# A change to a kernel

A Trainium2 kernel in Tile for eight cores. Each change is traced through the code before it is run; then its result is given, and at the end why.

## The inputs

From the reference program:

~~~python
D_MODEL = 1024
BATCH = 1
SEQ = 1024
DEPTH = 2
DEC_BATCH = 1
DEC_SEQ = 1024
PAST_LEN = 128
HEAD_DIM = 64
A_HEADS = 8
B_HEADS = 8
B_KV_HEADS = 2
A_WIDTH = A_HEADS * HEAD_DIM
B_WIDTH = B_HEADS * HEAD_DIM
B_KV_WIDTH = B_KV_HEADS * HEAD_DIM
MIX_WIDTH = A_WIDTH + B_WIDTH
ATTN_IN = 3 * A_WIDTH + B_WIDTH + 2 * B_KV_WIDTH + MIX_WIDTH
DILATED_PATTERNS = ((128, 1), (512, 4), (2048, 16))
ROPE_THETA = 500000.0
ROPE_DIM = HEAD_DIM // 4
AXIAL_THETA = 10000.0
GRID_W = 64
Q_BLOCK = 128
POOL_WINDOWS = (2, 4, 8, 16)
POOL_GROUPS = 4
POOL_WIDTH = D_MODEL
POOL_GROUP_DIM = POOL_WIDTH // POOL_GROUPS
NORM_EPS = 1e-6
NEG_INF = -1e30
kernel_name = 'hybrid_dilated_axial_pool_encoder'
_drawn_inputs = setup_float32
def setup_float32(seed: int = 0) -> dict:
    key = jax.random.key(0)
    ks = jax.random.split(key, 20)
    n_attn = (DEPTH + 1) // 2
    n_pool = DEPTH // 2
    f32 = jnp.float32
    nrm = lambda k, shp: jax.random.normal(k, shp, f32)
    return {
        'x_prompt': nrm(ks[0], (BATCH, SEQ, D_MODEL)),
        'x_sample': nrm(ks[1], (DEC_BATCH, DEC_SEQ, D_MODEL)),
        'c_prompt': nrm(ks[2], (BATCH, D_MODEL)),
        'c_sample': nrm(ks[3], (DEC_BATCH, D_MODEL)),
        'ada_w': nrm(ks[4], (DEPTH, D_MODEL, 3 * D_MODEL)) * (0.3 * D_MODEL ** -0.5),
        'ada_b': nrm(ks[5], (DEPTH, 3 * D_MODEL)) * 0.01,
        'pre_norm': 1.0 + 0.05 * nrm(ks[6], (DEPTH, D_MODEL)),
        'post_norm': 1.0 + 0.05 * nrm(ks[7], (DEPTH, D_MODEL)),
        'attn_w_in': nrm(ks[8], (n_attn, D_MODEL, ATTN_IN)) * D_MODEL ** -0.5,
        'attn_q_norm': 1.0 + 0.05 * nrm(ks[9], (n_attn, HEAD_DIM)),
        'attn_k_norm': 1.0 + 0.05 * nrm(ks[10], (n_attn, HEAD_DIM)),
        'attn_w_out': nrm(ks[11], (n_attn, MIX_WIDTH, D_MODEL)) * MIX_WIDTH ** -0.5,
        'pool_w_in': nrm(ks[12], (n_pool, D_MODEL, 2 * POOL_WIDTH)) * D_MODEL ** -0.5,
        'pool_w_grp': nrm(ks[13], (n_pool, POOL_GROUPS, POOL_GROUP_DIM, POOL_GROUP_DIM)) * POOL_GROUP_DIM ** -0.5,
        'pool_scale': 1.0 + 0.1 * nrm(ks[14], (n_pool, POOL_WIDTH)),
        'pool_w_out': nrm(ks[15], (n_pool, POOL_WIDTH, D_MODEL)) * POOL_WIDTH ** -0.5,
    }
def setup_float32(seed=0):
    import zlib
    import numpy as np
    out = dict(_drawn_inputs(seed))
    spreads = {}
    factors = {'ada_b': 3.244,
     'pre_norm': 3.012,
     'post_norm': 4.116,
     'attn_q_norm': 8.0,
     'attn_k_norm': 8.0,
     'pool_scale': 3.119}
    for name, (base, spread) in spreads.items():
        noise = np.random.default_rng([zlib.crc32(name.encode()), seed]).standard_normal(out[name].shape)
        drawn = base * np.exp(spread * noise) if base else spread * noise
        out[name] = __import__('jax').numpy.asarray(drawn.astype(out[name].dtype))
    for name, factor in factors.items():
        out[name] = (out[name] * factor).astype(out[name].dtype)
    return out
def setup_inputs():
    return {k: jnp.asarray(v).astype(jnp.bfloat16) for k, v in setup_float32(0).items()}
~~~

## The kernel

This version passes the check below. Parts that the changes do not touch are left out, as marked.

~~~python
import numpy as np
import concourse.bass as bass
from concourse import mybir
F32 = mybir.dt.float32
BF = mybir.dt.bfloat16
H16 = mybir.dt.float16
ACT = mybir.ActivationFunctionType
ALU = mybir.AluOpType
AX = mybir.AxisListType
ET = mybir.EngineType
GROUPS = [list(range(8))]
MESH = ("core_a", "core_b", "hbm")
# ... lines 13 to 20 left out
def _tables():
    t = np.arange(1024, dtype=np.float64)
    T = {}
# ... lines 24 to 62 left out
    on = np.kron(np.eye(2), np.ones((64, 64))) / 64.0
    ond = np.zeros((128, 128))
    ond[0:64] = 1 / 64.0
    ident = np.eye(128)
# ... lines 67 to 69 left out
    T["mh"] = _h(np.concatenate([ident, pa, pbd, dup_i, dup_p, on, ond, np.ones((128, 128)), onesH], 1))
    T["mb"] = _bf(np.concatenate([ident, ident * (-1.0 / 64)], 1))
    p = np.arange(128)[:, None]
    cc = np.arange(256)[None, :]
    nat = (cc - p >= 0) & (cc - p <= 128)
    NEG = -60000.0
    mult = []
    for b in range(2):
        d = 128 * b + p - cc
        mult.append((np.abs(d) <= 64).astype(int) + (d % 4 == 0))
    mult = np.stack(mult, 1)
    lg = np.where(mult == 0, NEG, np.where(mult == 2, np.log(2.0), 0.0))
    mx = np.where(mult == 0, NEG, 0.0)
    nm = np.where(nat, 0.0, NEG)
    T["mk"] = _h(np.concatenate([nm, lg.reshape(128, 512), mx.reshape(128, 512)], 1))
    pc = np.zeros((8, 128, 530))
    for r in range(8):
        tt = 128 * r + np.arange(128)
        for g, w in enumerate((1, 2, 4, 8)):
            cnt = np.clip(tt + w, 0, 1024) - np.clip(tt - w, 0, 1024)
            pc[r, :, 128 * g:128 * g + 128] = 1.0 / cnt
        m = np.ones(16)
        if r == 0:
            m[0:8] = 0
        if r == 7:
            m[8:16] = 0
        pc[r, :, 512:528] = m
        pc[r, :, 528] = 1.0 - r // 4
        pc[r, :, 529] = r // 4
    T["pc"] = _h(pc)
    return T
# ... lines 101 to 107 stand in the diff
        es.enter_context(nc.allow_non_contiguous_dma("small vectors"))
        es.enter_context(nc.allow_low_precision("fp16/bf16 operands"))
        W = es.enter_context(tc.sbuf_pool(name="w", bufs=1))
        PS = es.enter_context(tc.psum_pool(name="ps", bufs=1))
# ... lines 112 to 129 stand in the diff
        wsrc = ins["attn_w_in"][0].rearrange("(k p) n -> p k n", p=128)
        x0 = [W.tile([128, 1024], BF, name=f"x0_{s}") for s in range(2)]
# ... lines 132 to 137 stand in the diff
            src = (ins["x_prompt"] if s == 0 else ins["x_sample"])[0].rearrange("(i p) n -> p i n", p=128)
            def wl(ct, col, n=128, o=0):
                nc.sync.dma_start(out=win[:, :, ct, o:o + n], in_=wsrc[:, :, col:col + n])
            for q in range(4):
                nc.sync.dma_start(out=xb[:, 2 * q:2 * q + 2, :], in_=src[:, 2 * q:2 * q + 2, :])
# ... lines 143 to 175 stand in the diff
        permA, permB, dupI, dupP = (mh[:, 128 * i:128 * i + 128] for i in range(1, 5))
        onesB, onesD, ones = (mh[:, 128 * i:128 * i + 128] for i in range(5, 8))
        onesH = [mh[:, 1024 + 0:1024 + 64]]
        identb = mb[:, 0:128]
        nident = mb[:, 128:256]
        small = W.tile([128, 64], F32, name="small")
        mhalf = small[:, 0:8]
        nc.vector.memset(small[:, 0:8], -0.5)
        epst = small[:, 8:9]
        nc.vector.memset(epst, 1e-6)
        scs = W.tile([128, 8, 2], BF, name="scs")
        tnh = W.tile([128, 8, 2], F32, name="tnh")
        nc.scalar.activation(tnh[:], cT[:], ACT.Tanh, scale=0.5)
        sc2 = W.tile([128, 8, 2], F32, name="sc2")
# ... lines 190 to 211 stand in the diff
        xT = E.tile([128, 8, 1024], H16, name="xT", tag="big2")
        S1 = es.enter_context(tc.sbuf_pool(name="scr", bufs=2))
        def rstd_of(dst, ss, n, rows=128):
            nc.gpsimd.tensor_scalar(out=dst, in0=ss, scalar1=1.0 / 1024, scalar2=1e-6, op0=ALU.mult, op1=ALU.add)
            nc.gpsimd.tensor_tensor(out=dst, in0=dst, in1=mhalf[0:rows, 0:n], op=ALU.pow)
        for i in range(8):
            scr = S1.tile([128, 1024], BF, name="scr")
# ... lines 219 to 225 stand in the diff
                nc.vector.tensor_copy(xT[:, :, 128 * i:128 * i + 128], pt[:])
            else:
                nc.scalar.copy(xT[:, :, 128 * i:128 * i + 128], pt[:])
        pwsrc = ins["pool_w_in"][0].rearrange("(k p) n -> p k n", p=128)
        pwout = E.tile([128, 8, 1024], BF, name="pwout", tag="big0")
        nc.sync.dma_start(out=pwout[:], in_=ins["pool_w_out"][0].rearrange("(k p) n -> p k n", p=128))
        pwinu = E.tile([128, 8, 1024], BF, name="pwinu", tag="big1")
# ... lines 233 to 239 stand in the diff
            nc.vector.tensor_scalar(out=tp[:], in0=m0v[:, lo:lo + 8, 0], scalar1=bias, scalar2=sel[:, 0:1], op0=ALU.add, op1=ALU.mult)
            tq = W.tile([128, 8], F32, name=f"pickq{lo}")
            nc.vector.tensor_scalar(out=tq[:], in0=m0v[:, lo:lo + 8, 1], scalar1=bias, scalar2=sel[:, 1:2], op0=ALU.add, op1=ALU.mult)
            nc.vector.tensor_tensor(out=dst, in0=tp[:], in1=tq[:], op=ALU.add)
        selF = W.tile([128, 2], F32, name="selF")
        nc.vector.tensor_copy(selF[:], sel)
        sel = selF[:]
        zcol = W.tile([128, 2], F32, name="zcol")
        nc.vector.memset(zcol[:, 0:1], 0.0)
        nc.vector.memset(zcol[:, 1:2], 1.0)
        pick(sh0[:], 0, zcol[:, 0:1])
        pick(a0[:], 8, zcol[:, 1:2])
        nc.vector.tensor_tensor(out=a0[:], in0=a0[:], in1=vecs[:, 0, :], op=ALU.mult)
        hT = E.tile([128, 8, 1024], H16, name="hT", tag="big3")
        for k in range(8):
            nc.vector.tensor_scalar(out=hT[:, k, :], in0=xT[:, k, :], scalar1=a0[:, k:k + 1], scalar2=sh0[:, k:k + 1],
# ... lines 256 to 262 stand in the diff
                for k in range(8):
                    nc.tensor.matmul(o[:, 512 * hf:512 * hf + 512], lhsT=win[:, k, ct, :], rhs=hT[:, k, 512 * hf:512 * hf + 512],
                                     start=(k == 0), stop=(k == 7))
# ... lines 266 to 447 stand in the diff
            nc.vector.tensor_copy(y[g][:, 1:8, 0:8], y[g][:, 0:7, 128:136])
            nc.vector.tensor_copy(y[g][:, 0:7, 136:144], y[g][:, 1:8, 8:16])
# ... lines 450 to 456 stand in the diff
                    st = pst(f"stB{h}{k}{hf}")
                    nc.tensor.matmul(st[:], lhsT=kBa[:, 128 * k:128 * k + 128], rhs=qBa[h][:, 512 * hf:512 * hf + 512], start=True, stop=True)
# ... lines 459 to 492 stand in the diff
                        lo, hi, c0 = nat_range(i)
                        n = hi - lo
                        nc.tensor.matmul(st[:, q, c0:c0 + n], lhsT=ident, rhs=maskN[:, c0:c0 + n], start=True, stop=False, skip_group_check=True)
                        nc.tensor.matmul(st[:, q, c0:c0 + n], lhsT=kAa[h][:, 128 * i:128 * i + 128], rhs=qAa[h][:, lo:hi], start=False, stop=True, skip_group_check=True)
# ... lines 497 to 503 stand in the diff
                pf, sf = p[:].rearrange("p a b -> p (a b)"), st[:].rearrange("p a b -> p (a b)")
                nc.scalar.activation(pf[:, lo_:hi_], sf[:, lo_:hi_], ACT.Exp)
                for q in range(2):
                    if u < 4:
                        i = 2 * u + q
                        lo, hi, c0 = nat_range(i)
                        for bank in range(2):
                            a, b = max(lo, 512 * bank), min(hi, 512 * bank + 512)
                            if a < b:
                                pv(o[:, a:b], vnA[h][:, i, :], p[:, q, c0 + a - lo:c0 + b - lo], bank)
                    else:
# ... lines 515 to 549 stand in the diff
            c = cnt[0]
            cnt[0] += 2
            scr = S1.tile([128, 1024], BF, name="scr")
            nc.scalar.activation(scr[0:rows, :], m[0:rows, :], ACT.Square, accum_out=stat[0:rows, c:c + 1])
            rstd_of(stat[0:rows, c + 1:c + 2], stat[0:rows, c:c + 1], 1, rows)
            t = S2.tile([128, 1024], F32, name="rest")
            nc.vector.scalar_tensor_tensor(out=t[0:rows, :], in0=m[0:rows, :], scalar=stat[0:rows, c + 1:c + 2], in1=gb, op0=ALU.mult, op1=ALU.mult)
            nc.vector.tensor_tensor(out=xout, in0=t[0:rows, :], in1=xin, op=ALU.add)
        def norm1(x1, rows, nm):
            c = cnt[0]
            cnt[0] += 2
            scr = S1.tile([128, 1024], BF, name="scr")
            nc.scalar.activation(scr[0:rows, :], x1, ACT.Square, accum_out=stat[0:rows, c:c + 1])
            rstd_of(stat[0:rows, c + 1:c + 2], stat[0:rows, c:c + 1], 1, rows)
            xo = R.tile([128, 1024], H16, name="xn1" + nm)
            nc.vector.tensor_scalar(out=xo[0:rows, :], in0=x1, scalar1=stat[0:rows, c + 1:c + 2], scalar2=None, op0=ALU.mult)
            return xo
        hT1 = [R.tile([128, 8, NT], H16, name=f"hT1_{s}") for s in range(2)]
        mH = po("mH")
        yh = R.tile([128, 8, 64], BF, name="yh")
# ... lines 570 to 574 left out
        for hf in range(2):
            for kt in range(8):
                nc.tensor.matmul(mH[0:64, 512 * hf:512 * hf + 512], lhsT=yh[:, kt, :], rhs=wout[:, kt, 512 * hf:512 * hf + 512],
                                 start=(kt == 0), stop=(kt == 7))
        x1h = R.tile([64, 1024], F32, name="x1h")
        residual(mH, 64, GbH[:], x0h[:], x1h[:], "h")
        xnh = norm1(x1h[:], 64, "h")
        ph = pst("ph", (128, 8, 64), H16)
        for k in range(8):
            nc.tensor.transpose(ph[:, k, :], xnh[0:64, 128 * k:128 * k + 128], ident[0:64, 0:64])
        for s in range(2):
            for e, c0 in ((0, 0), (8, 136)):
                th_ = S2.tile([128, 8, 8], F32, name="thh")
                nc.vector.tensor_tensor(out=th_[:], in0=ph[:, :, 48 * s + e:48 * s + e + 8], in1=a1[:, s, :].unsqueeze(2).to_broadcast([128, 8, 8]), op=ALU.mult)
                nc.vector.tensor_tensor(out=hT1[s][:, :, c0:c0 + 8], in0=th_[:], in1=s1[:, s, :].unsqueeze(2).to_broadcast([128, 8, 8]), op=ALU.add)
        x1 = [R.tile([128, 1024], F32, name=f"x1_{s}") for s in range(2)]
        for s in range(2):
# ... lines 592 to 599 left out
            pt = pst(f"pt1{s}", (128, 8, 128), H16)
# ... lines 601 to 609 left out
        fin = [E.tile([128, 8, 1024], BF, name=f"fin{s}", tag=("big3", "big1")[s]) for s in range(1)]
        for s in range(2):
# ... lines 612 to 622 left out
            og = po(f"og{s}")
# ... lines 624 to 627 left out
            th = S2.tile([128, 1024], BF, name="th")
# ... lines 629 to 658 left out
            if s:
                fin.append(E.tile([128, 8, 1024], BF, name="fin1", tag="big1"))
            fo = R.tile([128, 1024], BF, name=f"fo{s}")
            residual(m, 128, Gb[:, 1, s, :], x1[s][:], fo[:], f"f{s}")
            with tc.collective(replica_groups=GROUPS, shared_outs=[fin[s][:]], sems=1) as cc:
                inc = cc.remote_dma_broadcast_einops(fin[s][:], fo[:], remote_sem=cc.sems[0], repeat="R p n -> S p R n")
                cc.wait_inc(cc.sems[0], inc, acquire=[fin[s][:]])
            nc.sync.dma_start(out=outs[s][0].rearrange("(r p) n -> p r n", p=128), in_=fin[s][:])
~~~

## The check

Each version is built for the chip and then run in the instruction-level simulator with its race detector on. The run must end, and the outputs must be finite and agree with the reference within bounds. A version can fail by a data race, a semaphore race, a deadlock, NaN or inf, wrong values, a read of memory that it has not written, or a refusal by the build. The simulator fills memory that was never written with NaN and refuses most reads of bytes that still belong to an earlier tile. Tile gives a tile its slot at its first write; tiles of one tag take their slots in the order in which the code first writes them, while other ready work may be reordered; a deadlock over slots is found when the kernel is built.

## Change 1, to the kernel above

~~~diff
--- before.py
+++ after.py
@@ -101,7 +101,6 @@
 def kernel(tc, ins, outs):
     nc = tc.nc
     T = {k: nc.inline_tensor(v, name="tb_" + k) for k, v in _tables().items()}
-    pid = nc.partition_id(engines=[ET.SP])
     import contextlib
     es = contextlib.ExitStack()
     with es:
@@ -112,18 +111,17 @@
         def po(name):
             return PS.tile([128, 1024], F32, name=name, tag="o", bufs=2)
         def pst(name, shape=(128, 512), dt=F32):
-            return PS.tile(list(shape), dt, name=name, tag="st", bufs=4)
+            return PS.tile(list(shape), dt, name=name, tag="st", bufs=2)
+        def pmx(name, shape=(128, 512), dt=F32):
+            return PS.tile(list(shape), dt, name=name, tag="mx", bufs=2)
         cT = W.tile([128, 8, 2], BF, name="cT")
         nc.sync.dma_start(out=cT[:, :, 0], in_=ins["c_prompt"][0].rearrange("(p k) -> p k", k=8))
         nc.sync.dma_start(out=cT[:, :, 1], in_=ins["c_sample"][0].rearrange("(p k) -> p k", k=8))
         E = es.enter_context(tc.sbuf_pool(name="early", bufs=1))
-        adaw = [E.tile([128, 8, 384], BF, name="adaw0", tag="adaw"), None]
-        nc.sync.dma_start(out=adaw[0][:], in_=ins["ada_w"][0].rearrange("(p k) n -> p k n", k=8))
-        adab = W.tile([128, 2, 3], BF, name="adab")
+        adaw = E.tile([128, 2, 8, 384], BF, name="adaw", tag="big3")
         for l in range(2):
-            nc.sync.dma_start(out=adab[:, l, :], in_=ins["ada_b"][l].rearrange("(c p) -> p c", p=128))
+            nc.sync.dma_start(out=adaw[:, l], in_=ins["ada_w"][l].rearrange("(p k) n -> p k n", k=8))
         mh = W.tile([128, 8 * 128 + 64], H16, name="mh")
-        nc.sync.dma_start(out=mh[:], in_=T["mh"][:])
         mb = W.tile([128, 256], BF, name="mb")
         xb = E.tile([128, 8, 1024], BF, name="xb", tag="big0")
         win = W.tile([128, 8, 7, 128], BF, name="win")
@@ -132,6 +130,17 @@
         x0h = W.tile([64, 1024], BF, name="x0h")
         nc.vector.memset(x0h[:], 0.0)
         QB, KV, QA, KA, VA, GA, GB = range(7)
+        rope = W.tile([128, 4, 1024], H16, name="rope")
+        adab = W.tile([128, 2, 3], BF, name="adab")
+        vecs = W.tile([128, 5, 8], BF, name="vecs")
+        gn = W.tile([128, 2], BF, name="gn")
+        pc = W.tile([128, 530], H16, name="pc")
+        nc.scalar.dma_start(out=mh[:], in_=T["mh"][:])
+        for l in range(2):
+            nc.scalar.dma_start(out=adab[:, l, :], in_=ins["ada_b"][l].rearrange("(c p) -> p c", p=128))
+        for i, (k, l) in enumerate((("pre_norm", 0), ("pre_norm", 1), ("post_norm", 0), ("post_norm", 1), ("pool_scale", 0))):
+            if i == 0:
+                nc.scalar.dma_start(out=vecs[:, i, :], in_=ins[k][l].rearrange("(k p) -> p k", p=128))
         for arm in tc.SwitchCoreId([ET.SP], n=128):
             r = arm.logical % 8
             s, j = r // 4, r % 4
@@ -143,33 +152,31 @@
             wl(QB, 1536 + 128 * j)
             wl(KV, 2048 + 64 * (j // 2), 64, 0)
             wl(KV, 2176 + 64 * (j // 2), 64, 64)
+            for i, k in enumerate(("cB", "sB")):
+                nc.sync.dma_start(out=rope[:, i, :], in_=T[k][:])
+            nc.sync.dma_start(out=mb[:], in_=T["mb"][:])
+            nc.sync.dma_start(out=pc[:], in_=T["pc"][r])
+            for o in (0, 64):
+                nc.sync.dma_start(out=gn[o:o + 64, 0:1], in_=ins["attn_q_norm"][0].rearrange("(p o) -> p o", o=1))
+            nc.sync.dma_start(out=gn[0:64, 1:2], in_=ins["attn_k_norm"][0].rearrange("(p o) -> p o", o=1))
             wl(QA, 128 * j)
             wl(KA, 512 + 128 * j)
+            for i, k in enumerate(("cA", "sA")):
+                nc.sync.dma_start(out=rope[:, 2 + i, :], in_=T[k][:])
+            wl(GB, 2304 + 512 + 128 * j)
             wl(VA, 1024 + 128 * j)
             wl(GA, 2304 + 128 * j)
-            wl(GB, 2304 + 512 + 128 * j)
             for q, xx in enumerate((ins["x_prompt"], ins["x_sample"])):
                 a = max(128 * r - 8, 0)
                 b = min(128 * r + 128, 1016)
                 nc.sync.dma_start(out=x0h[48 * q:48 * q + 8, :], in_=xx[0, a:a + 8, :])
                 nc.sync.dma_start(out=x0h[48 * q + 8:48 * q + 16, :], in_=xx[0, b:b + 8, :])
-        rope = W.tile([128, 4, 1024], H16, name="rope")
-        for i, k in enumerate(("cB", "sB", "cA", "sA")):
-            nc.sync.dma_start(out=rope[:, i, :], in_=T[k][:])
-        nc.sync.dma_start(out=mb[:], in_=T["mb"][:])
+                nc.sync.dma_start(out=x0[q][:], in_=xx[0, 128 * r:128 * r + 128, :])
         mk = W.tile([128, 1280], H16, name="mk")
         nc.sync.dma_start(out=mk[:], in_=T["mk"][:])
-        pc = W.tile([128, 530], H16, name="pc")
-        nc.sync.dma_start(out=pc[:], in_=T["pc"][bass.ds(pid, 1), :, :].rearrange("a p n -> (a p) n"))
-        vecs = W.tile([128, 5, 8], BF, name="vecs")
         for i, (k, l) in enumerate((("pre_norm", 0), ("pre_norm", 1), ("post_norm", 0), ("post_norm", 1), ("pool_scale", 0))):
-            nc.sync.dma_start(out=vecs[:, i, :], in_=ins[k][l].rearrange("(k p) -> p k", p=128))
-        gn = W.tile([128, 2], BF, name="gn")
-        for o in (0, 64):
-            nc.sync.dma_start(out=gn[o:o + 64, 0:1], in_=ins["attn_q_norm"][0].rearrange("(p o) -> p o", o=1))
-            nc.sync.dma_start(out=gn[o:o + 64, 1:2], in_=ins["attn_k_norm"][0].rearrange("(p o) -> p o", o=1))
-        for s, k in enumerate(("x_prompt", "x_sample")):
-            nc.sync.dma_start(out=x0[s][:], in_=ins[k][0][bass.ds(pid * 128, 128), :])
+            if i > 0:
+                nc.sync.dma_start(out=vecs[:, i, :], in_=ins[k][l].rearrange("(k p) -> p k", p=128))
         wgrp = W.tile([128, 4, 2, 256], BF, name="wgrp")
         nc.sync.dma_start(out=wgrp[:], in_=ins["pool_w_grp"][0].rearrange("g (k p) n -> p g k n", p=128))
         ident = mh[:, 0:128]
@@ -190,22 +197,23 @@
         nc.vector.scalar_tensor_tensor(out=sc2[:], in0=tnh[:], scalar=1.0, in1=cT[:], op0=ALU.add, op1=ALU.mult)
         scf = W.tile([128, 8, 2], H16, name="scf")
         nc.vector.tensor_scalar(out=scf[:], in0=sc2[:], scalar1=0.5, scalar2=None, op0=ALU.mult)
-        modl = [W.tile([128, 3, 2], F32, name=f"modl{l}") for l in range(2)]
-        moda = [W.tile([128, 8, 3, 2], F32, name=f"moda{l}") for l in range(2)]
-        def ada(l):
-            pm = pst(f"pm{l}", (128, 3, 2))
+        nc.scalar.preload_act_table_set("natural_log_exp_and_others")
+        modl = W.tile([128, 2, 6], F32, name="modl")
+        moda = W.tile([128, 8, 2, 6], F32, name="moda")
+        pm = pst("pm", (128, 2, 3, 2))
+        for l in range(2):
             for ct in range(3):
                 for k in range(8):
-                    nc.tensor.matmul(pm[:, ct, :], lhsT=adaw[l][:, k, 128 * ct:128 * ct + 128], rhs=scf[:, k, :],
+                    nc.tensor.matmul(pm[:, l, ct, :], lhsT=adaw[:, l, k, 128 * ct:128 * ct + 128], rhs=scf[:, k, :],
                                      start=(k == 0), stop=(k == 7))
-            nc.vector.tensor_tensor(out=modl[l][:], in0=pm[:], in1=adab[:, l, :].unsqueeze(2).to_broadcast([128, 3, 2]), op=ALU.add)
-            with tc.collective(replica_groups=GROUPS, shared_outs=[moda[l][:]], sems=1) as cc:
-                inc = cc.remote_dma_broadcast_einops(moda[l][:], modl[l][:], remote_sem=cc.sems[0],
-                                                     repeat="R p c s -> S p R c s")
-                cc.wait_inc(cc.sems[0], inc, acquire=[moda[l][:]])
-        ada(0)
-        adaw[1] = E.tile([128, 8, 384], BF, name="adaw1", tag="adaw")
-        nc.sync.dma_start(out=adaw[1][:], in_=ins["ada_w"][1].rearrange("(p k) n -> p k n", k=8))
+        nc.vector.tensor_tensor(out=modl[:].rearrange("p l (c s) -> p (l c) s", s=2), in0=pm[:].rearrange("p l c s -> p (l c) s"),
+                                in1=adab[:].rearrange("p l c -> p (l c)").unsqueeze(2).to_broadcast([128, 6, 2]), op=ALU.add)
+        with tc.collective(replica_groups=GROUPS, shared_outs=[moda[:]], sems=1) as cc:
+            inc = cc.remote_dma_broadcast_einops(moda[:], modl[:], remote_sem=cc.sems[0], repeat="R p l c -> S p R l c")
+            cc.wait_inc(cc.sems[0], inc, acquire=[moda[:]])
+        modv = W.tile([128, 2, 24, 2], F32, name="modv")
+        def unpack(l, eng):
+            eng.tensor_copy(modv[:, l].rearrange("p (r c) s -> p r (c s)", c=3), moda[:, :, l, :])
         ssx = W.tile([128, 8], F32, name="ssx")
         rsx = W.tile([128, 8], F32, name="rsx")
         xn = E.tile([128, 8, 1024], H16, name="xn", tag="big1")
@@ -219,7 +227,7 @@
             nc.scalar.activation(scr[:], xb[:, i, :], ACT.Square, accum_out=ssx[:, i:i + 1])
             rstd_of(rsx[:, i:i + 1], ssx[:, i:i + 1], 1)
             nc.vector.tensor_scalar(out=xn[:, i, :], in0=xb[:, i, :], scalar1=rsx[:, i:i + 1], scalar2=None, op0=ALU.mult)
-            pt = pst(f"pt{i}", (128, 8, 128), H16)
+            pt = (pst, pmx)[i % 2](f"pt{i}", (128, 8, 128), H16)
             for k in range(8):
                 nc.tensor.transpose(pt[:, k, :], xn[:, i, 128 * k:128 * k + 128], ident)
             if i % 2:
@@ -233,7 +241,8 @@
         nc.sync.dma_start(out=pwinu[:], in_=pwsrc[:, :, 0:1024])
         a0 = W.tile([128, 8], F32, name="a0")
         sh0 = W.tile([128, 8], F32, name="sh0")
-        m0v = moda[0][:].rearrange("p r c s -> p (r c) s")
+        unpack(0, nc.vector)
+        m0v = modv[:, 0]
         sel = pc[:, 528:530]
         def pick(dst, lo, bias):
             tp = W.tile([128, 8], F32, name=f"pick{lo}")
@@ -256,7 +265,6 @@
                                     op0=ALU.mult, op1=ALU.add)
         pwing = E.tile([128, 8, 1024], BF, name="pwing", tag="big2")
         nc.sync.dma_start(out=pwing[:], in_=pwsrc[:, :, 1024:2048])
-        ada(1)
         def proj(ct):
             o = po(f"pj{ct}")
             for hf in range(2):
@@ -266,182 +274,120 @@
             return o
         gs = W.tile([128, 2], F32, name="gs")
         nc.vector.tensor_scalar(out=gs[:, 0:1], in0=gn[:, 0:1], scalar1=0.125, scalar2=None, op0=ALU.mult)
-        nc.vector.tensor_copy(gs[:, 1:2], gn[:, 1:2])
+        nc.vector.tensor_copy(gs[0:64, 1:2], gn[0:64, 1:2])
         es2 = contextlib.ExitStack()
         A = es2.enter_context(tc.sbuf_pool(name="attn", bufs=1))
         S2 = es2.enter_context(tc.sbuf_pool(name="scr2", bufs=2))
-        def rope_finish(base, perm_lhsT, base_lhsT, nk, ci, out, rstd, nm):
-            for hf in range(2):
-                sl = slice(512 * hf, 512 * hf + 512)
-                pp = pst(f"pp{nm}{hf}")
-                nc.tensor.matmul(pp[:], lhsT=perm_lhsT, rhs=base[0:nk, sl], start=True, stop=True)
-                t1 = S2.tile([128, 512], H16, name="rt1")
-                nc.vector.tensor_tensor(out=t1[:], in0=pp[:], in1=rope[:, ci + 1, sl], op=ALU.mult)
-                t2 = S2.tile([128, 512], H16, name="rt2")
-                if base_lhsT is None:
-                    nc.vector.tensor_tensor(out=t2[:], in0=base[:, sl], in1=rope[:, ci, sl], op=ALU.mult)
-                else:
-                    pi = pst(f"pi{nm}{hf}")
-                    nc.tensor.matmul(pi[:], lhsT=base_lhsT, rhs=base[0:nk, sl], start=True, stop=True)
-                    nc.vector.tensor_tensor(out=t2[:], in0=pi[:], in1=rope[:, ci, sl], op=ALU.mult)
-                if rstd is None:
-                    nc.vector.tensor_tensor(out=out[:, sl], in0=t1[:], in1=t2[:], op=ALU.add)
-                else:
-                    t3 = S2.tile([128, 512], H16, name="rt3")
-                    nc.vector.tensor_tensor(out=t3[:], in0=t1[:], in1=t2[:], op=ALU.add)
-                    nc.vector.tensor_tensor(out=out[:, sl], in0=t3[:], in1=rstd[:, sl], op=ALU.mult)
-        def rstd_cols(o, np_, lhsT, nm):
-            sq = S1.tile([128, 1024], BF, name="sq" + nm, tag="scr")
-            r = A.tile([128, 1024], H16, name="rs" + nm)
-            nc.scalar.activation(sq[0:np_, :], o[0:np_, :], ACT.Square)
-            for hf in range(2):
-                sl = slice(512 * hf, 512 * hf + 512)
-                pq = pst(f"pq{nm}{hf}")
-                nc.tensor.matmul(pq[:], lhsT=lhsT, rhs=sq[0:np_, sl], start=True, stop=True)
-                ln = S2.tile([128, 512], F32, name="ln", tag="f5", bufs=4)
-                nc.scalar.activation(ln[:], pq[:], ACT.Ln, bias=epst)
-                nc.scalar.activation(r[:, sl], ln[:], ACT.Exp, scale=-0.5)
-            return r
-        oqb = proj(QB)
-        qg = A.tile([128, 1024], H16, name="qg", tag="base", bufs=2)
-        nc.scalar.activation(qg[:], oqb[:], ACT.Copy, scale=gs[:, 0:1])
-        rq = rstd_cols(oqb, 128, onesB, "q")
-        okv = proj(KV)
-        kg = A.tile([128, 1024], H16, name="kg", tag="base", bufs=2)
-        nc.scalar.activation(kg[0:64, :], okv[0:64, :], ACT.Copy, scale=gs[0:64, 1:2])
-        vTB = A.tile([128, 1024], BF, name="vTB")
-        nc.scalar.copy(vTB[64:128, :], okv[64:128, :])
-        rk = rstd_cols(okv, 64, onesD[0:64, :], "k")
-        qB = A.tile([128, 1024], H16, name="qB")
-        rope_finish(qg, permB, None, 128, 0, qB, rq[:], "qb")
-        kB = A.tile([128, 1024], H16, name="kB")
-        rope_finish(kg, dupP[0:64, :], dupI[0:64, :], 64, 0, kB, rk[:], "kb")
-        def augs(src, h, dt, nm, kval=None):
-            a = A.tile([65, 1024], dt, name=nm)
-            nc.vector.tensor_copy(a[0:64, :], src[64 * h:64 * h + 64, :])
-            if kval is not None:
-                nc.gpsimd.memset(a[64:65, :], kval)
-            return a
-        kBa = augs(kB, 0, H16, "kBa", 64.0)
-        qBa = [augs(qB, h, H16, f"qBa{h}") for h in range(2)]
+        SP_ = es2.enter_context(tc.sbuf_pool(name="p", bufs=4))
+        def aug(nm, val):
+            t = A.tile([65, 1024], H16, name=nm)
+            nc.gpsimd.memset(t[64:65, :], val)
+            return t
+        kBa = aug("kBa", 64.0)
+        qBa = [aug(f"qBa{h}", 0.0) for h in range(2)]
+        kAa = [aug(f"kAa{h}", 64.0) for h in range(2)]
+        qAa = [aug(f"qAa{h}", 0.0) for h in range(2)]
         mzB = A.tile([128, 2, 8, 65], BF, name="mzB")
         nc.gpsimd.memset(mzB[:], 0.0)
         mzA = A.tile([128, 2, 16, 65], BF, name="mzA")
         nc.gpsimd.memset(mzA[:], 0.0)
         mxp = A.tile([128, 2, 8, 2], F32, name="mxp")
-        def smaxB(i):
-            for kh in range(2):
-                ss = [pst(f"sb{i}{kh}{h}") for h in range(2)]
-                for h in range(2):
+        def rope_finish(base, perm, nk, ci, outs_, rstd, nm, eng):
+            for hf in range(2):
+                sl = slice(512 * hf, 512 * hf + 512)
+                pp = pst(f"pp{nm}{hf}")
+                nc.tensor.matmul(pp[0:nk, :], lhsT=perm[0:nk, 0:nk], rhs=base[0:nk, sl], start=True, stop=True)
+                t2 = S2.tile([128, 512], H16, name="rt2")
+                eng.tensor_tensor(out=t2[0:nk, :], in0=base[0:nk, sl], in1=rope[0:nk, ci, sl], op=ALU.mult)
+                t1 = S2.tile([128, 512], H16, name="rt1")
+                nc.vector.tensor_tensor(out=t1[0:nk, :], in0=pp[0:nk, :], in1=rope[0:nk, ci + 1, sl], op=ALU.mult)
+                if rstd is None:
+                    x, y_, op = t1, t2, ALU.add
+                else:
+                    t3 = S2.tile([128, 512], H16, name="rt3")
+                    nc.vector.tensor_tensor(out=t3[0:nk, :], in0=t1[0:nk, :], in1=t2[0:nk, :], op=ALU.add)
+                    x, y_, op = t3, None, ALU.mult
+                for h, o in enumerate(outs_):
                     hs = slice(64 * h, 64 * h + 64)
-                    nc.tensor.matmul(ss[h][:], lhsT=qB[hs, 128 * i:128 * i + 128], rhs=kB[hs, 512 * kh:512 * kh + 512],
-                                     start=True, stop=True)
-                for h in range(2):
-                    nc.vector.tensor_reduce(out=mxp[:, h, i, kh:kh + 1], in_=ss[h][:], axis=AX.X, op=ALU.max)
+                    i1 = y_[hs, :] if rstd is None else rstd[hs, sl]
+                    nc.vector.tensor_tensor(out=o[0:64, sl], in0=x[hs, :], in1=i1, op=op)
+        def rstd_cols(o, np_, lhsT, nm):
+            sq = S1.tile([128, 1024], BF, name="sq" + nm, tag="scr")
+            r = A.tile([128, 1024], H16, name="rs" + nm)
+            nc.scalar.activation(sq[0:np_, :], o[0:np_, :], ACT.Square)
+            for hf in range(2):
+                sl = slice(512 * hf, 512 * hf + 512)
+                pq = pmx(f"pq{nm}{hf}")
+                nc.tensor.matmul(pq[0:np_, :], lhsT=lhsT, rhs=sq[0:np_, sl], start=True, stop=True)
+                ln = S2.tile([128, 512], F32, name="ln", tag="f5", bufs=4)
+                nc.scalar.activation(ln[0:np_, :], pq[0:np_, :], ACT.Ln, bias=epst[0:np_, :])
+                nc.scalar.activation(r[0:np_, sl], ln[0:np_, :], ACT.Exp, scale=-0.5)
+            return r
+        oqb = proj(QB)
+        rq = rstd_cols(oqb, 128, onesB, "q")
+        qg = A.tile([128, 1024], H16, name="qg", tag="base", bufs=2)
+        nc.vector.tensor_scalar(out=qg[:], in0=oqb[:], scalar1=gs[:, 0:1], scalar2=None, op0=ALU.mult)
+        okv = proj(KV)
+        rk = rstd_cols(okv, 64, onesB[0:64, 0:64], "k")
+        kg = A.tile([128, 1024], H16, name="kg", tag="base", bufs=2)
+        nc.vector.tensor_scalar(out=kg[0:64, :], in0=okv[0:64, :], scalar1=gs[0:64, 1:2], scalar2=None, op0=ALU.mult)
+        vTB = A.tile([128, 1024], BF, name="vTB")
+        nc.scalar.copy(vTB[64:128, :], okv[64:128, :])
+        rope_finish(qg, permB, 128, 0, qBa, rq, "qb", nc.vector)
+        rope_finish(kg, permB, 64, 0, [kBa], rk, "kb", nc.vector)
+        def smaxB(h):
+            for i in range(8):
+                for kh in range(2):
+                    ss = pmx(f"sb{h}{i}{kh}")
+                    nc.tensor.matmul(ss[:], lhsT=qBa[h][:, 128 * i:128 * i + 128], rhs=kBa[:, 512 * kh:512 * kh + 512], start=True, stop=True)
+                    nc.vector.tensor_reduce(out=mxp[:, h, i, kh:kh + 1], in_=ss[:], axis=AX.X, op=ALU.max)
+            nc.vector.tensor_tensor(out=mzB[:, h, :, 64], in0=mxp[:, h, :, 0], in1=mxp[:, h, :, 1], op=ALU.max)
+            for hf in range(2):
+                pr = pmx(f"prB{h}{hf}")
+                for c in range(4):
+                    nc.tensor.matmul(pr[0:65, 128 * c:128 * c + 128], lhsT=mzB[:, h, 4 * hf + c, :], rhs=nident, start=True, stop=True)
+                nc.scalar.copy(qBa[h][64:65, 512 * hf:512 * hf + 512], pr[64:65, :])
+        smaxB(0)
         oqa = proj(QA)
         qa0 = A.tile([128, 1024], H16, name="qa0", tag="base", bufs=2)
         nc.scalar.mul(qa0[:], oqa[:], 0.125)
-        qA = A.tile([128, 1024], H16, name="qA")
-        rope_finish(qa0, permA, None, 128, 2, qA, None, "qa")
         oka = proj(KA)
         ka0 = A.tile([128, 1024], H16, name="ka0", tag="base", bufs=2)
         nc.scalar.copy(ka0[:], oka[:])
-        kA = A.tile([128, 1024], H16, name="kA")
-        rope_finish(ka0, permA, None, 128, 2, kA, None, "ka")
-        kAa = [augs(kA, h, H16, f"kAa{h}", 64.0) for h in range(2)]
-        qAa = [augs(qA, h, H16, f"qAa{h}") for h in range(2)]
-        for i in range(4):
-            smaxB(i)
-        ova = proj(VA)
-        vTA = A.tile([128, 1024], BF, name="vTA")
-        nc.scalar.copy(vTA[:], ova[:])
-        for i in range(4, 8):
-            smaxB(i)
-        sg = []
-        for ct, nm in ((GA, "a"), (GB, "b")):
-            og = proj(ct)
-            th = S2.tile([128, 1024], BF, name="th")
-            nc.scalar.activation(th[:], og[:], ACT.Tanh, scale=0.5)
-            g = A.tile([128, 1024], BF, name="sg" + nm)
-            nc.vector.scalar_tensor_tensor(out=g[:], in0=th[:], scalar=1.0, in1=og[:], op0=ALU.add, op1=ALU.mult)
-            sg.append(g)
-        wout = E.tile([128, 8, 1024], BF, name="wout", tag="big3")
-        nc.sync.dma_start(out=wout[:], in_=ins["attn_w_out"][0].rearrange("(k p) n -> p k n", p=128))
         vnA = [A.tile([128, 8, 128], BF, name=f"vnA{h}") for h in range(2)]
         vcA = [A.tile([128, 8, 128], BF, name=f"vcA{h}") for h in range(2)]
         vB = [A.tile([128, 8, 128], BF, name=f"vB{h}") for h in range(2)]
         for h in range(2):
             o1 = 64 * (1 - h)
-            for t in (vnA[h], vcA[h], vB[h]):
+            for t in (vB[h], vnA[h], vcA[h]):
                 nc.gpsimd.memset(t[:, :, o1:o1 + 64], 1.0)
-        pvb = pst("pvb", (128, 8, 64), BF)
+        pvb = pmx("pvb", (128, 8, 64), BF)
         for i in range(8):
             nc.tensor.transpose(pvb[:, i, :], vTB[64:128, 128 * i:128 * i + 128], identb[64:128, 64:128])
         for h in range(2):
-            nc.vector.tensor_copy(vB[h][:, :, 64 * h:64 * h + 64], pvb[:])
-        pvn = pst("pvn", (128, 8, 128), BF)
-        for i in range(8):
-            nc.tensor.transpose(pvn[:, i, :], vTA[:, 128 * i:128 * i + 128], identb)
-        for h in range(2):
-            nc.vector.tensor_copy(vnA[h][:, :, 64 * h:64 * h + 64], pvn[:, :, 64 * h:64 * h + 64])
-        pvc = pst("pvc", (128, 8, 128), BF)
-        vTAc = vTA[:].rearrange("p (t r) -> p r t", r=4)
-        for r in range(4):
-            for b in range(2):
-                nc.tensor.transpose(pvc[:, 2 * r + b, :], vTAc[:, r, 128 * b:128 * b + 128], identb)
-        for h in range(2):
-            nc.vector.tensor_copy(vcA[h][:, :, 64 * h:64 * h + 64], pvc[:, :, 64 * h:64 * h + 64])
-        nc.vector.tensor_tensor(out=mzB[:, :, :, 64], in0=mxp[:, :, :, 0], in1=mxp[:, :, :, 1], op=ALU.max)
-        for h in range(2):
-            for hf in range(2):
-                pr = pst(f"prB{h}{hf}")
-                for c in range(4):
-                    nc.tensor.matmul(pr[0:65, 128 * c:128 * c + 128], lhsT=mzB[:, h, 4 * hf + c, :], rhs=nident, start=True, stop=True)
-                nc.scalar.copy(qBa[h][64:65, 512 * hf:512 * hf + 512], pr[64:65, :])
-        qAc = qA[:].rearrange("p (t r) -> p r t", r=4)
-        kAc = kA[:].rearrange("p (t r) -> p r t", r=4)
-        maskN = mk[:, 0:256]
-        maskL = mk[:, 256:768].rearrange("p (b c) -> p b c", b=2)
-        maskX = mk[:, 768:1280].rearrange("p (b c) -> p b c", b=2)
-        def nat_range(i):
-            lo = max(128 * i - 64, 0)
-            hi = min(128 * i + 192, 1024)
-            return lo, hi, lo - (128 * i - 64)
-        def smaxA(u):
-            ss = [pst(f"sa{u}{h}", (128, 2, 256)) for h in range(2)]
-            info = []
-            for q in range(2):
-                idx = 2 * u + q
-                for h in range(2):
-                    hs = slice(64 * h, 64 * h + 64)
-                    if idx < 8:
-                        lo, hi, o = nat_range(idx)
-                        n = hi - lo
-                        l, rr, msk = qA[hs, 128 * idx:128 * idx + 128], kA[hs, lo:hi], maskN[:, o:o + n]
-                    else:
-                        r, b = (idx - 8) // 2, (idx - 8) % 2
-                        n = 256
-                        l, rr, msk = qAc[hs, r, 128 * b:128 * b + 128], kAc[hs, r, :], maskX[:, b, :]
-                    nc.tensor.matmul(ss[h][:, q, 0:n], lhsT=l, rhs=rr, start=True, stop=True)
-                    info.append((h, q, n, msk, idx))
-            for h, q, n, msk, idx in info:
-                sc = S2.tile([128, 256], BF, name="sascr")
-                nc.vector.tensor_tensor_reduce(out=sc[:, 0:n], in0=ss[h][:, q, 0:n], in1=msk, op0=ALU.add, op1=ALU.max,
-                                               scale=1.0, scalar=-1e30, accum_out=mzA[:, h, idx, 64:65])
-        SP_ = es2.enter_context(tc.sbuf_pool(name="p", bufs=4))
+            nc.scalar.copy(vB[h][:, :, 64 * h:64 * h + 64], pvb[:])
         y = [A.tile([128, 8, NT], BF, name=f"y{g}") for g in range(2)]
         ya = [W.tile([128, 8, NT], BF, name=f"ya{g}") for g in range(2)]
         for g in range(2):
             nc.gpsimd.memset(y[g][:, 0, 0:8], 0.0)
             nc.gpsimd.memset(y[g][:, 7, 136:144], 0.0)
+        sg = [None, None]
+        def gate(g, ct, nm):
+            og = proj(ct)
+            th = S1.tile([128, 1024], BF, name="th", tag="scr")
+            nc.scalar.activation(th[:], og[:], ACT.Tanh, scale=0.5)
+            sg[g] = A.tile([128, 1024], BF, name="sg" + nm)
+            nc.vector.scalar_tensor_tensor(out=sg[g][:], in0=th[:], scalar=1.0, in1=og[:], op0=ALU.add, op1=ALU.mult)
         def normalise(o, h, g):
             vs, ds = slice(64 * h, 64 * h + 64), slice(64 * (1 - h), 64 * (1 - h) + 64)
             for hf in range(2):
                 sl = slice(512 * hf, 512 * hf + 512)
-                rd = S2.tile([128, 512], F32, name="rd", tag="f5", bufs=4)
-                nc.vector.reciprocal(rd[vs, :], o[ds, sl])
+                ln = S2.tile([128, 512], F32, name="lnd", tag="f5", bufs=4)
+                nc.scalar.activation(ln[vs, :], o[ds, sl], ACT.Ln)
+                rd = S2.tile([128, 512], BF, name="rd", tag="rd", bufs=4)
+                nc.scalar.activation(rd[vs, :], ln[vs, :], ACT.Exp, scale=-1.0)
                 rg = S2.tile([128, 512], F32, name="rg", tag="f5", bufs=4)
-                nc.gpsimd.tensor_tensor(out=rg[vs, :], in0=rd[vs, :], in1=sg[g][vs, sl], op=ALU.mult)
+                nc.vector.tensor_tensor(out=rg[vs, :], in0=rd[vs, :], in1=sg[g][vs, sl], op=ALU.mult)
                 nc.vector.scalar_tensor_tensor(out=y[g][vs, 4 * hf:4 * hf + 4, 8:136], in0=o[vs, sl].rearrange("p (s t) -> p s t", s=4), scalar=0.5,
                                                in1=rg[vs, :].rearrange("p (s t) -> p s t", s=4), op0=ALU.mult, op1=ALU.mult)
         def exchange(g):
@@ -450,7 +396,7 @@
             with tc.collective(replica_groups=GROUPS, shared_outs=[ya[g][:]], sems=1) as cc:
                 inc = cc.remote_dma_broadcast_einops(ya[g][:], y[g][:], remote_sem=cc.sems[0], rearrange="R p S t -> S p R t")
                 cc.wait_inc(cc.sems[0], inc, acquire=[ya[g][:]])
-        for h in range(2):
+        def attnB(h):
             o = po(f"oB{h}")
             for k in range(8):
                 for hf in range(2):
@@ -459,34 +405,53 @@
                     p = SP_.tile([128, 512], BF, name="pB")
                     nc.scalar.activation(p[:], st[:], ACT.Exp)
                     nc.tensor.matmul(o[:, 512 * hf:512 * hf + 512], lhsT=vB[h][:, k, :], rhs=p[:], start=(k == 0), stop=(k == 7))
-                if h == 0:
-                    smaxA(k)
-            normalise(o, h, 1)
-        exchange(1)
-        for h in range(2):
-            for hf in range(2):
-                pn = pst(f"prN{h}{hf}")
+            return o
+        maskN = mk[:, 0:256]
+        maskL = mk[:, 256:768].rearrange("p (b c) -> p b c", b=2)
+        maskX = mk[:, 768:1280].rearrange("p (b c) -> p b c", b=2)
+        qc = [qAa[h][:].rearrange("p (t r) -> p r t", r=4) for h in range(2)]
+        kc = [kAa[h][:].rearrange("p (t r) -> p r t", r=4) for h in range(2)]
+        def nat_range(i):
+            lo = max(128 * i - 64, 0)
+            hi = min(128 * i + 192, 1024)
+            return lo, hi, lo - (128 * i - 64)
+        def smaxA(h):
+            for u in range(8):
+                ss = pmx(f"sa{u}{h}", (128, 2, 256))
+                for q in range(2):
+                    idx = 2 * u + q
+                    if idx < 8:
+                        lo, hi, o = nat_range(idx)
+                        n = hi - lo
+                        l, rr, msk = qAa[h][:, 128 * idx:128 * idx + 128], kAa[h][:, lo:hi], maskN[:, o:o + n]
+                    else:
+                        r, b = (idx - 8) // 2, (idx - 8) % 2
+                        n = 256
+                        l, rr, msk = qc[h][:, r, 128 * b:128 * b + 128], kc[h][:, r, :], maskX[:, b, :]
+                    nc.tensor.matmul(ss[:, q, 0:n], lhsT=l, rhs=rr, start=True, stop=True)
+                    sc = S2.tile([128, 256], BF, name="sascr")
+                    nc.vector.tensor_tensor_reduce(out=sc[:, 0:n], in0=ss[:, q, 0:n], in1=msk, op0=ALU.add, op1=ALU.max,
+                                                   scale=1.0, scalar=-1e30, accum_out=mzA[:, h, idx, 64:65])
+            for hf in range(2):
+                sl = slice(512 * hf, 512 * hf + 512)
+                pn = pmx(f"prN{h}{hf}")
                 for c in range(4):
                     nc.tensor.matmul(pn[0:65, 128 * c:128 * c + 128], lhsT=mzA[:, h, 4 * hf + c, :], rhs=nident, start=True, stop=True)
-                pq = pst(f"prC{h}{hf}", (128, 128, 4))
+                tn = S2.tile([65, 512], F32, name="tn", tag="f5", bufs=4)
+                nc.scalar.copy(tn[64:65, :], pn[64:65, :])
+                pq = pmx(f"prC{h}{hf}", (128, 128, 4))
                 for r in range(4):
                     nc.tensor.matmul(pq[0:65, :, r], lhsT=mzA[:, h, 8 + 2 * r + hf, :], rhs=nident, start=True, stop=True)
-                tn = S2.tile([65, 512], F32, name="tn", tag="f5", bufs=4)
-                nc.vector.tensor_copy(tn[64:65, :], pn[64:65, :])
-                nc.vector.tensor_tensor(out=qAa[h][64:65, 512 * hf:512 * hf + 512], in0=tn[64:65, :],
-                                        in1=pq[64:65].rearrange("p a b -> p (a b)"), op=ALU.min)
-        for h in range(2):
+                nc.vector.tensor_tensor(out=qAa[h][64:65, sl], in0=tn[64:65, :], in1=pq[64:65].rearrange("p a b -> p (a b)"), op=ALU.min)
+        def attnA(h):
             o = po(f"oA{h}")
             oc = o[:].rearrange("p (t r) -> p r t", r=4)
-            qc = qAa[h][:].rearrange("p (t r) -> p r t", r=4)
-            kc = kAa[h][:].rearrange("p (t r) -> p r t", r=4)
             first = [True, True]
             def pv(ob, lhsT, rhs, bank):
                 nc.tensor.matmul(ob, lhsT=lhsT, rhs=rhs, start=first[bank], stop=True, skip_group_check=True)
                 first[bank] = False
             for u in range(8):
                 st = pst(f"stA{h}{u}", (128, 2, 256))
-                blocks = []
                 for q in range(2):
                     if u < 4:
                         i = 2 * u + q
@@ -497,7 +462,7 @@
                     else:
                         r, b = u - 4, q
                         nc.tensor.matmul(st[:, q, :], lhsT=ident, rhs=maskL[:, b, :], start=True, stop=False, skip_group_check=True)
-                        nc.tensor.matmul(st[:, q, :], lhsT=kc[:, r, 128 * b:128 * b + 128], rhs=qc[:, r, :], start=False, stop=True, skip_group_check=True)
+                        nc.tensor.matmul(st[:, q, :], lhsT=kc[h][:, r, 128 * b:128 * b + 128], rhs=qc[h][:, r, :], start=False, stop=True, skip_group_check=True)
                 p = SP_.tile([128, 2, 256], BF, name="pB")
                 lo_ = 64 if u == 0 else 0
                 hi_ = 448 if u == 3 else 512
@@ -515,35 +480,72 @@
                         r = u - 4
                         for bank in range(2):
                             pv(oc[:, r, 128 * bank:128 * bank + 128], vcA[h][:, 2 * r + q, :], p[:, q, 128 * bank:128 * bank + 128], bank)
-            normalise(o, h, 0)
+            return o
+        gate(1, GB, "b")
+        gate(0, GA, "a")
+        nc.scalar.preload_act_table_set("natural_log_exp_and_others")
+        o = attnB(0)
+        normalise(o, 0, 1)
+        smaxB(1)
+        rope_finish(qa0, permA, 128, 2, qAa, None, "qa", nc.gpsimd)
+        rope_finish(ka0, permA, 128, 2, kAa, None, "ka", nc.gpsimd)
+        o = attnB(1)
+        normalise(o, 1, 1)
+        smaxA(0)
+        ova = proj(VA)
+        vTA = A.tile([128, 1024], BF, name="vTA")
+        nc.scalar.copy(vTA[:], ova[:])
+        pvn = pst("pvn", (128, 8, 128), BF)
+        for i in range(8):
+            nc.tensor.transpose(pvn[:, i, :], vTA[:, 128 * i:128 * i + 128], identb)
+        for h in range(2):
+            nc.vector.tensor_copy(vnA[h][:, :, 64 * h:64 * h + 64], pvn[:, :, 64 * h:64 * h + 64])
+        pvc = pst("pvc", (128, 8, 128), BF)
+        vTAc = vTA[:].rearrange("p (t r) -> p r t", r=4)
+        for r in range(4):
+            for b in range(2):
+                nc.tensor.transpose(pvc[:, 2 * r + b, :], vTAc[:, r, 128 * b:128 * b + 128], identb)
+        for h in range(2):
+            nc.vector.tensor_copy(vcA[h][:, :, 64 * h:64 * h + 64], pvc[:, :, 64 * h:64 * h + 64])
+        wout = E.tile([128, 8, 1024], BF, name="wout", tag="big3")
+        nc.sync.dma_start(out=wout[:], in_=ins["attn_w_out"][0].rearrange("(k p) n -> p k n", p=128))
+        exchange(1)
+        G = W.tile([128, 2, 2, 8], F32, name="G")
+        a1 = W.tile([128, 2, 8], F32, name="a1")
+        s1 = W.tile([128, 2, 8], F32, name="s1")
+        unpack(1, nc.gpsimd)
+        for s in range(2):
+            for l in range(2):
+                nc.gpsimd.tensor_tensor(out=G[:, l, s, :], in0=modv[:, l, 16:24, s], in1=vecs[:, 2 + l, :], op=ALU.mult)
+            nc.gpsimd.tensor_copy(s1[:, s, :], modv[:, 1, 0:8, s])
+            nc.gpsimd.tensor_scalar(out=a1[:, s, :], in0=modv[:, 1, 8:16, s], scalar1=1.0, scalar2=None, op0=ALU.add)
+            nc.gpsimd.tensor_tensor(out=a1[:, s, :], in0=a1[:, s, :], in1=vecs[:, 1, :], op=ALU.mult)
+        psc = W.tile([128, 8], F32, name="psc")
+        nc.gpsimd.tensor_scalar(out=psc[:], in0=vecs[:, 4, :], scalar1=0.5, scalar2=None, op0=ALU.mult)
+        Gb = W.tile([128, 2, 2, 1024], H16, name="Gb")
+        GbH = W.tile([64, 1024], H16, name="GbH")
+        def make_gb(l, s):
+            for hf in range(2):
+                pg = pst(f"pg{l}{s}{hf}")
+                for k in range(4):
+                    dg = S2.tile([128, 128], H16, name="dg")
+                    nc.gpsimd.tensor_scalar(out=dg[:], in0=ident, scalar1=G[:, l, s, 4 * hf + k:4 * hf + k + 1], scalar2=None, op0=ALU.mult)
+                    nc.tensor.matmul(pg[:, 128 * k:128 * k + 128], lhsT=ones, rhs=dg[:], start=True, stop=True)
+                nc.scalar.copy(Gb[:, l, s, 512 * hf:512 * hf + 512], pg[:])
+                if l == 0:
+                    nc.scalar.copy(GbH[32 * s:32 * s + 32, 512 * hf:512 * hf + 512], pg[32 * s:32 * s + 32, :])
+        for l in range(2):
+            for s in range(2):
+                make_gb(l, s)
+        o = attnA(0)
+        normalise(o, 0, 0)
+        smaxA(1)
+        o = attnA(1)
+        normalise(o, 1, 0)
         exchange(0)
         es2.close()
         S2 = es.enter_context(tc.sbuf_pool(name="scr3", bufs=2))
         R = es.enter_context(tc.sbuf_pool(name="rows", bufs=1))
-        G = W.tile([128, 2, 2, 8], F32, name="G")
-        a1 = W.tile([128, 2, 8], F32, name="a1")
-        s1 = W.tile([128, 2, 8], F32, name="s1")
-        for s in range(2):
-            for l in range(2):
-                mv = moda[l][:].rearrange("p r c s -> p (r c) s")
-                nc.gpsimd.tensor_tensor(out=G[:, l, s, :], in0=mv[:, 16:24, s], in1=vecs[:, 2 + l, :], op=ALU.mult)
-            nc.gpsimd.tensor_copy(s1[:, s, :], mv[:, 0:8, s])
-            nc.gpsimd.tensor_scalar(out=a1[:, s, :], in0=mv[:, 8:16, s], scalar1=1.0, scalar2=None, op0=ALU.add)
-            nc.gpsimd.tensor_tensor(out=a1[:, s, :], in0=a1[:, s, :], in1=vecs[:, 1, :], op=ALU.mult)
-        psc = W.tile([128, 8], F32, name="psc")
-        nc.gpsimd.tensor_scalar(out=psc[:], in0=vecs[:, 4, :], scalar1=0.5, scalar2=None, op0=ALU.mult)
-        Gb = R.tile([128, 2, 2, 1024], H16, name="Gb")
-        GbH = R.tile([64, 1024], H16, name="GbH")
-        for l in range(2):
-            for s in range(2):
-                pg = po(f"pg{l}{s}")
-                for k in range(8):
-                    dg = S2.tile([128, 128], H16, name="dg")
-                    nc.gpsimd.tensor_scalar(out=dg[:], in0=ident, scalar1=G[:, l, s, k:k + 1], scalar2=None, op0=ALU.mult)
-                    nc.tensor.matmul(pg[:, 128 * k:128 * k + 128], lhsT=ones, rhs=dg[:], start=True, stop=True)
-                nc.scalar.copy(Gb[:, l, s, :], pg[:])
-        nc.vector.tensor_copy(GbH[0:32, :], Gb[0:32, 0, 0, :])
-        nc.vector.tensor_copy(GbH[32:64, :], Gb[32:64, 0, 1, :])
         stat = W.tile([128, 24], F32, name="stat")
         cnt = [0]
         def residual(m, rows, gb, xin, xout, nm):
~~~

### Trace

1. Inventory, in the diff's order.
- `pid` is removed. PSUM tag "st" goes from 4 to 2 buffers, and a new tag "mx" has 2.
- `adaw` becomes one tile in slot "big3". `rope`, `vecs`, `gn` and `pc` are declared earlier, and some loads move to the scalar queue.
- `rope`, `mb`, `pc`, `gn` and `x0` loads move into the `SwitchCoreId` arms.
- Two ada collectives merge into one over `moda[128,8,2,6]`, and `unpack` fills `modv`.
- `pt` alternates tags. `gs`/`gn` column 1 is cut to 64 rows.
- Rope writes straight into `qBa`, `kBa`, `qAa`, `kAa`, and `qB/kB/qA/kA` go away.
- Max passes use 65 rows. `normalise` uses Ln and Exp. Phases are reordered. `Gb`/`GbH` move to pool W and are built before attention A.

2. PSUM total: "o" is `[128,1024]` F32, two banks, twice: 4. "st" takes 2 and "mx" takes 2. Total 8 banks of 2 KiB, which is the whole memory. `pt`, at `(128, 8, 128)` H16, is 2048 bytes, one bank. `pm` needs 48 bytes. It fits.

3. Loads in the arms. `T["pc"][r]` is 128 by 530, matching `pc`. `x0[q]` takes rows 128r to 128r+128: r=0 gives 0:128, r=3 gives 384:512, r=7 gives 896:1024. These are the rows the removed `pid` form named. All four rope indices are written: 0 and 1 by `cB`,`sB`, 2 and 3 by `cA`,`sA`. `vecs` column 0 comes from the scalar queue, columns 1 to 4 from sync, on disjoint bytes. No printed reader of `pid` remains; the left-out lines cannot be checked.

4. Is `gn[64:128, 1]` read while unwritten? Its load is now only `gn[0:64, 1:2]`. The copy became `gs[0:64, 1:2]`, and the one reader is `scalar1=gs[0:64, 1:2]`. Column 0 is still loaded at both o=0 and o=64. Nothing touches the empty half.

5. Ada layout. Matmuls write `pm[:, l, ct, :]` in six successive groups of 8, each starting at k=0. A later start clears bits in the bank, not data, and the earlier groups are finished, so the sums stand. The add gives `modl[p, l, (c s)]`, six values per layer, with `adab` flattened to `(l c)` and broadcast over s. The broadcast places core R at `moda[:, R, l, :]`. `unpack` views `modv[:, l]` as `p r (c s)` with r=8, 3·2=6, so index 3R+c, s holds core R's chunk c. That is the old `(r c) s` order. `m0v[:, 0:8, 0]`, `[8:16]` and `[16:24]` keep their meaning. `unpack(1, nc.gpsimd)` precedes the reads for `G`, `s1` and `a1`.

6. Slot "big3" holds `adaw` (12288 bytes), `hT` (16384), `wout`, `fin0`, first written in that order. Could `wout` wait for a reader of `hT` that comes later? Projection order is QB, KV, QA, KA, GB, GA, VA, and `ova = proj(VA)` stands above the `wout` DMA. `hT` itself waits only for the `pm` matmuls, which also feed its own `a0`. No cycle forms there.

7. Rope into augmented tiles. For keys, nk=64: `perm[0:64, 0:64]` with `base[0:64]` yields 64 rows, then `o[0:64, sl]` for h=0. For queries h=1 reads `x[64:128]` and `rstd[64:128]`; both SBUF inputs start in the same quadrant, with the output at 0. The Trainium skill warns about two SBUF inputs starting in different quadrants; this pair does not. `eng=nc.gpsimd` only reads `base` and `rope`, both SBUF, while `pp` in PSUM is read by `nc.vector`. The permutation table's construction is left out; `permB` is named block-diagonal over heads, and duplication is no longer needed because one `kBa` serves both heads.

8. Row 64. `aug` memsets it: 64.0 for keys, 0.0 for queries. In `smaxB(h)` the product adds 0·64 = 0, so maxima are unshifted. Only after all 16 reductions does `qBa[h][64:65]` receive the −max/64 row. For h=1 the row is still zero until `smaxB(1)`, which precedes `attnB(1)`. `smaxA(h)` reads `qAa[h]` over all 65 rows, then writes its row, before `attnA(h)`. `mzA` indices run over u=0 (0,1), u=4 (8,9), u=7 (14,15): all 16 are filled before `prN` and `prC`.

9. Tag "base", two buffers: `qg`, `kg`, `qa0`, `ka0`. Their rope calls read `qg` and `kg` before `qa0` is written; then `qa0` and `ka0` occupy both slots until their own rope calls. No fifth tile follows. Tag "scr" now includes `th`, read in the same gate. `f5`, four buffers, has at most two live per half in `normalise` and one in `smaxA`. "mx" tiles are each evacuated before the second next one.

10. `normalise`. Ln takes `o[ds, sl]` and writes `ln[vs, :]`, so lanes shift by 64, as the earlier reciprocal did. Is the denominator positive? Value tiles carry 1.0 in the other 64 columns, and P is exp of scores less the row maximum. A bf16-rounded maximum near 512 is off by at most about 2, so the sum is at least about e^−2. Ln is finite; Exp with scale −1 gives the reciprocal. `rd` in BF costs roughly 0.2 to 0.4 percent, close to other BF operands here such as `p` and `y`.

11. Tables. `Tanh` follows the first preload and a second preload follows the gates. The Trainium skill says a load is put before every activation that needs one, so a reordered preload changes cost, not values.

12. Space in the attention phase, bytes per partition. W: about 56,200, with `Gb` 8192 and `GbH` 2048. E: 65,536. S1: 4,096. A: about 54,000 without the four removed 2048 tiles. S2: 6144+8192+4096+1024+512 = 19,968. SP_: 4,096. Sum about 203,900 against roughly 212,992, so near 9,000 remain. The old `adaw` tag's 6144 is gone.

13. Moved `make_gb`: `dg` comes from `S2` of es2, still open; `pg` is one bank of 512 columns filled by k=0..3, read by scalar copies. `GbH` rows 32s:32s+32 from l=0 equal the former copies. `exchange(1)` follows both heads' `normalise(..., 1)`, and `exchange(0)` follows both for 0; pad columns of `y` keep their memsets.

14. Weighing. No fault emerged. The riskiest new access is the 65-row max pass, which would shift or read unwritten bytes from row 64; `nc.gpsimd.memset(t[64:65, :], val)` closes it. Residual doubt lies in the preload call, table accuracy and unseen lines. The forecast is that the version passes.

Verdict before the run: it passes the check (chance of passing: 82 in 100).

### Result

The version passed the check.

## Why change 1 passed

A near version read memory that it had not written, or went out of bounds:

~~~text
concourse.bass_interp.WorkerFailure: Worker process crashed during simulation: 2 (exit code 1), 3 (exit code 1), 5 (exit code 1), 6 (exit code 1), 8 (exit code 1)
Worker 2 raised RuntimeError: Attempt to read data for sbuf tensor gn_120 (id: 18) accessed memory that's partially uninitialized
(The other workers' errors are in this exception's `raised`, and on stderr.)
~~~

From that version to this one:

~~~diff
--- before.py
+++ after.py
@@ -275,5 +275,5 @@
         gs = W.tile([128, 2], F32, name="gs")
         nc.vector.tensor_scalar(out=gs[:, 0:1], in0=gn[:, 0:1], scalar1=0.125, scalar2=None, op0=ALU.mult)
-        nc.vector.tensor_copy(gs[:, 1:2], gn[:, 1:2])
+        nc.vector.tensor_copy(gs[0:64, 1:2], gn[0:64, 1:2])
         es2 = contextlib.ExitStack()
         A = es2.enter_context(tc.sbuf_pool(name="attn", bufs=1))
~~~

The place that could most easily have broken is column 1 of `gn`. The change drops the loop over `o` for that column: the only remaining load is `nc.sync.dma_start(out=gn[0:64, 1:2], ...)`, so `gn[64:128, 1:2]` is never written. What keeps this right is the narrowed copy `nc.vector.tensor_copy(gs[0:64, 1:2], gn[0:64, 1:2])`, together with the only printed use of its copy in `gs`, `scalar1=gs[0:64, 1:2]`, where `kg` is made on 64 rows.

The near version differs in that copy alone: it still had `gs[:, 1:2], gn[:, 1:2]`. Its run stopped with "Attempt to read data for sbuf tensor gn_120 (id: 18) accessed memory that's partially uninitialized". The name and the word "partially" fit: 64 of 128 partitions written. The kernel before the change had the same full-height copy, protected by the load `gn[o:o+64, 1:2]` for both values of `o`.

The deciding rule is the checker's: a `tensor_copy` that reads SBUF bytes that nothing wrote is refused, even where the result goes unused. It comes from the stated check and the message, not from a skill page. Not run: on a chip the near version's spare half of `gs` would hold unused values, since no printed line reads it.

The trace in hindsight. The forecast was right. Step 4 decided it: it paired the halved load with the narrowed copy and with the one reader on 64 rows, which is exactly what the near version lacked. Recounted: 8 PSUM banks, 12288 bytes for `adaw`, 19,968 for `S2` and about 203,900 in all hold. 

Step 3 could not see the left-out lines for other readers of `pid`; step 7 took the form of `permB` from its name; step 12 could count pool W from the printed tiles only. The pass settles for the simulator that the build fits, that `preload_act_table_set` is accepted, and that the Ln and Exp reciprocal stays within bounds.

To carry over. When a change halves the rows a load fills, check every later read of that tile, full-height copies into another tile included, even where the extra rows are never used.
